# A change to a kernel

A Trainium2 kernel in Tile. Each change is traced through the code before it is run; then its result is given, and at the end why.

## The inputs

From the reference program:

~~~python
D_MODEL = 1024
BATCH = 1
SEQ = 1024
DEPTH = 1
HEAD_DIM = 64
ATTN_WIDTH = D_MODEL // 2
N_ATTN_HEADS = ATTN_WIDTH // HEAD_DIM
REC_WIDTH = D_MODEL - ATTN_WIDTH
REC_BLOCKS = 8
REC_BLOCK = REC_WIDTH // REC_BLOCKS
MIX_WIDTH = ATTN_WIDTH + REC_WIDTH
IN_WIDTH = 3 * ATTN_WIDTH + 2 * REC_WIDTH
REC_CONV = 4
LRU_C = 8.0
D_FF = 3 * D_MODEL
FFN_CONV = 3
WINDOW_DILATIONS = ((128, 1), (512, 4), (2048, 16))
BLOCK = 128
ROPE_THETA = 10000.0
EPS = 1e-6
NEG_INF = -1e30
kernel_name = "hybrid_dilated_attn_rglru_convffn"
_first_inputs = setup_inputs
_narrow_inputs = setup_inputs
~~~

The reference program's inputs, by name, type and shape:

~~~text
x: float32 [1, 1024, 1024]
positions: int32 [1, 1024]
g_mix: float32 [1, 1024]
w_in: float32 [1, 1024, 2560]
q_norm_g: float32 [1, 64]
k_norm_g: float32 [1, 64]
rec_conv_w: float32 [1, 4, 512]
rec_conv_b: float32 [1, 512]
w_rg: float32 [1, 8, 64, 64]
b_rg: float32 [1, 8, 64]
w_ig: float32 [1, 8, 64, 64]
b_ig: float32 [1, 8, 64]
lru_lambda: float32 [1, 512]
g_attn_out: float32 [1, 512]
g_rec_out: float32 [1, 512]
w_out: float32 [1, 1024, 1024]
g_ffn: float32 [1, 1024]
w_up: float32 [1, 1024, 6144]
ffn_conv_w: float32 [1, 3, 6144]
ffn_conv_b: float32 [1, 6144]
w_down: float32 [1, 3072, 1024]
~~~

## The kernel

This version passes the check below. Parts that the changes do not touch are left out, as marked.

~~~python
from contextlib import ExitStack
import concourse.bass as bass
import concourse.tile as tile
from concourse import mybir
from concourse._compat import with_exitstack
F32 = mybir.dt.float32
F32R = mybir.dt.float32r
I32 = mybir.dt.int32
AF = mybir.ActivationFunctionType
OP = mybir.AluOpType
AX = mybir.AxisListType
PSUM = bass.MemoryType.PSUM
P = 128
S = 1024
D = 1024
NK = D // P
NT = S // P
H = 8
HD = 64
W = 512
DFF = 3072
NF = DFF // P
EPS = 1e-6
MAGIC = 12582912.0
INV2PI = 0.15915494309189535
PI2_1 = 6.28125
PI2_2 = 0.0019350051879882812
PI2_3 = 3.019916050561733e-07
PI = 3.1415925
E1 = 2.718281828459045
V_GMIX, V_GFFN, V_GATT, V_GREC = 0, 8, 16, 20
V_RCW, V_RCB, V_BRG, V_BIG, V_LAM = 24, 40, 44, 48, 52
V_FCW, V_FCB = 56, 200
NVEC = 248
NW2 = 9
NRAW = 3
C_MASK, C_MID, C_ID, C_ONE, C_SEL, C_BLK, C_FREQ = 0, 512, 640, 768, 896, 1024, 1028
NCST = 1072
@with_exitstack
def layer_kernel(ctx, tc, xN, xP, pos, vec, qkg, cst, w_in, w_rg, w_ig, w_out, w_up, w_down, out):
    nc = tc.nc
    V, A, G, T = nc.vector, nc.scalar, nc.gpsimd, nc.tensor
    def pool(name, side="left", space=bass.MemoryType.SB):
        st = ctx.enter_context(ExitStack())
        p = st.enter_context(tc.tile_pool(name=name, bufs=1, space=space, side=side, reuse_waits="tile"))
        return p, st
    cp, _ = pool("cp")
    sp, _ = pool("sp")
    sp.tile([P, 8], F32, name="even")
    pw, _ = pool("pw")
    py, py_close = pool("py")
    dr = ctx.enter_context(tc.tile_pool(name="dr", bufs=1, space=bass.MemoryType.DRAM))
    edge, _ = pool("edge", "right")
    edge.tile([P, 120], F32, name="edge")
    pr, pr_close = pool("pr", "right")
    pa, pa_close = pool("pa", "right")
    pk, pk_close = pool("pk")
    ps, ps_close = pool("psA", space=PSUM)
    cur = [ps]
    nmm = [3]
    def big(p, tag, bufs, dt=F32):
        return p.tile([P, S], dt, name=tag, tag=tag, bufs=bufs)
    nw2 = [0]
    attn = [False]
    def w2():
        nw2[0] += 1
        second = nw2[0] % NW2 >= NW2 - 2 and not attn[0]
        t = pw.tile([P, 2, W], F32R, name="w2", tag="w2b" if second else "w2", bufs=2 if second else NW2 - 2)
        return t[:, 0, :], t[:, 1, :]
    def stg():
        return py.tile([P, 2, W], F32R, name="stg", tag="stg", bufs=2)
    def mm(name="mm"):
        return cur[0].tile([P, S], F32, name=name, tag="mm", bufs=nmm[0])
    def sm(name="sm"):
        return cur[0].tile([P, W], F32, name=name, tag="sm", bufs=2)
    def cols(n, name, bufs=2):
        return sp.tile([P, n], F32, name=name, tag=name, bufs=bufs)
    def load_piece(src):
        raw = pw.tile([P, W], F32, name="raw", tag="raw", bufs=NRAW)
        nc.sync.dma_start(out=raw, in_=src)
        return raw
    def split_piece(raw, get=None, eng=None):
        hi, lo = get or w2()
        A.activation(hi, raw, AF.Copy)
        (eng or V).tensor_tensor(lo, raw, hi.bitcast(F32), op=OP.subtract)
        return hi, lo
    def mm3(dst, wh, wl, xh, xl, first, last):
        T.matmul(dst, wh, xh, start=first, stop=False)
        T.matmul(dst, wh, xl, start=False, stop=False)
        T.matmul(dst, wl, xh, start=False, stop=last)
    CH = [slice(0, 512), slice(512, 1024)]
    def blocked(x):
        return x.rearrange("p (q r i) -> p q r i", r=4, i=32)
    def natural(x):
        return x.rearrange("p (q i r) -> p q r i", r=4, i=32)
    consts = cp.tile([P, NCST], F32, name="consts")
    onesr = cp.tile([P, P], F32R, name="onesr")
    vecs = cp.tile([P, NVEC], F32, name="vecs")
    qkgs = cp.tile([P, 2 * HD], F32, name="qkgs")
    posi = cp.tile([P, NT], I32, name="posi")
# ... lines 101 to 107 left out
    def vc(base, i):
        return vecs[:, base + i:base + i + 1]
    mh = cp.tile([P, 1], F32, name="mh")
    V.memset(mh, -0.5)
    warm = cp.tile([P, 1], F32, name="warm")
    A.activation(warm, mh, AF.Tanh)
    nc.sync.dma_start(out=vecs, in_=vec)
    def win_src(k, g):
        return w_in[k * P:(k + 1) * P, g * W:(g + 1) * W]
    xraw, wraw = [], []
    def load_x(k):
        x = big(pa, "xr", 4) if k < 4 else big(pr, "cv", 5)
        src = xP[k * P:(k + 1) * P, :]
        if k == 0:
            nc.sync.dma_start(out=x[:, CH[0]], in_=src[:, CH[0]])
            wraw.append(load_piece(win_src(k, 3)))
            nc.sync.dma_start(out=x[:, CH[1]], in_=src[:, CH[1]])
        else:
            nc.sync.dma_start(out=x, in_=src)
            if k in (3, 5):
                w = big(pr, "lt", 3).rearrange("p (a w) -> p a w", a=2)
                nc.sync.dma_start(out=w, in_=w_in[k * P:(k + 2) * P, 3 * W:4 * W].rearrange("(a p) w -> p a w", p=P))
                wraw.extend([w[:, 0, :], w[:, 1, :]])
            elif k not in (4, 6):
                wraw.append(load_piece(win_src(k, 3)))
        xraw.append(x)
    wz = big(pa, "ga", 4)
    V.memset(wz[:, 0:W], 0.0)
    wp = sm("warm")
    for _ in range(3):
        T.matmul(wp[:, 0:384], wz[:, 0:P], wz[:, 0:384], start=True, stop=True)
    for k in range(4):
        load_x(k)
    nc.sync.dma_start(out=consts, in_=cst)
    G.tensor_copy(onesr, ones)
    nc.sync.dma_start(out=qkgs, in_=qkg)
    nc.sync.dma_start(out=posi, in_=pos)
    def rstd_cols(src, n, scale, name, bufs=2):
        ms = cols(n, name + "_m", bufs)
        V.tensor_scalar(ms, src, scale, EPS, op0=OP.mult, op1=OP.add)
        r = cols(n, name, bufs)
        G.tensor_tensor(r, ms, mh.to_broadcast([P, n]), op=OP.pow)
        return r
    def stat_cols(s2, p=None):
        p = sm("stat") if p is None else p
        for t in range(NT):
            T.matmul(p[:, t:t + 1], s2[:, t * P:(t + 1) * P], ones[:, 0:1], start=True, stop=True)
        return p
    def dg_tile(dt=F32):
        return py.tile([P, W], dt, name="dg", tag="dg", bufs=2)
    def rows_of(r, dst, get=None, split=False):
        parts, dt, lhs = [r], F32, ones
        if split:
            rh = sp.tile([P, NT], F32R, name="rh", tag="rh", bufs=1)
            rl = cols(NT, "rlo", 1)
            V.tensor_copy(rh, r)
            V.tensor_tensor(rl, r, rh.bitcast(F32), op=OP.subtract)
            parts, dt, lhs = [rh.bitcast(F32), rl], F32R, onesr
        for c in range(2):
            p = (get or sm)("rows")
            for i, part in enumerate(parts):
# ... lines 169 to 171 left out
                T.matmul(p, lhs, dg, start=i == 0, stop=i == len(parts) - 1)
            A.activation(dst[:, CH[c]], p, AF.Copy)
    s2 = big(pa, "ga", 4)
    xh, xl = [], []
    for k in range(NK):
        xh.append(big(pk, "xa", 16, F32R))
        xl.append(big(pk, "xa", 16, F32R))
    wxr, wgr = [], []
    xr01 = [mm("xr0"), mm("xr1")]
    for k in range(NK):
        x = xraw[k]
        cs = CH if k == 0 else [slice(0, S)]
        for i, c in enumerate(cs):
            A.activation(xh[k][:, c], x[:, c], AF.Copy, scale=vc(V_GMIX, k))
            if i == 0:
                wxr.append(split_piece(wraw[k]))
            V.scalar_tensor_tensor(xl[k][:, c], x[:, c], vc(V_GMIX, k), xh[k][:, c].bitcast(F32),
                                   op0=OP.mult, op1=OP.subtract)
        if k + 4 < NK:
            load_x(k + 4)
# ... lines 192 to 195 left out
    for k in range(NK):
        if k == 0:
            A.activation(s2, xraw[k], AF.Square)
        else:
            sq = big(pa, "ga", 4)
            A.activation(sq, xraw[k], AF.Square)
            G.tensor_tensor(s2, s2, sq, op=OP.add)
    def proj_f(w, f, name):
        p = mm(name)
        for k in range(NK):
            for c in range(2):
                mm3(p[:, CH[c]], w[k][0][:, f * P:(f + 1) * P], w[k][1][:, f * P:(f + 1) * P],
                    xh[k][:, CH[c]], xl[k][:, CH[c]], k == 0, k == NK - 1)
        return p
    def rope_tables():
        n = NT * 32
        wk = big(pa, "ga", 4)
        ang, kf, r, c = (wk[:, i * n:(i + 1) * n] for i in range(4))
        posf = cols(NT, "posf", 1)
        V.tensor_copy(posf, posi)
        a3 = ang.rearrange("p (t j) -> p t j", j=32)
        V.tensor_tensor(a3, posf.unsqueeze(2).to_broadcast([P, NT, 32]),
                        freq.unsqueeze(1).to_broadcast([P, NT, 32]), op=OP.mult)
        V.tensor_scalar(kf, ang, INV2PI, MAGIC, op0=OP.mult, op1=OP.add)
        V.tensor_scalar(kf, kf, MAGIC, None, op0=OP.subtract)
        V.scalar_tensor_tensor(r, kf, -PI2_1, ang, op0=OP.mult, op1=OP.add)
        V.scalar_tensor_tensor(r, kf, -PI2_2, r, op0=OP.mult, op1=OP.add)
# ... lines 223 to 229 left out
        cos3 = kf.rearrange("p (t j) -> p t j", j=32)
        gs = cols(4 * HD, "gs", 1)
        V.tensor_scalar(gs[:, 0:64], qkgs[:, 0:64], -0.125, None, op0=OP.mult)
        V.tensor_copy(gs[:, 64:128], qkgs[:, 64:128])
        V.tensor_scalar(gs[:, 128:256], gs[:, 0:128], -1.0, None, op0=OP.mult)
        tabs = []
        for i in range(2):
# ... lines 237 to 239 left out
            def gb(o):
                return gs[:, o:o + 32].unsqueeze(1).to_broadcast([P, NT, 32])
            V.tensor_tensor(ta[:, :, 0:32], cos3, gb(i * 64), op=OP.mult)
            V.tensor_tensor(ta[:, :, 32:64], cos3, gb(i * 64 + 32), op=OP.mult)
            V.tensor_tensor(tb[:, :, 0:32], sin3, gb(128 + i * 64 + 32), op=OP.mult)
            V.tensor_tensor(tb[:, :, 32:64], sin3, gb(i * 64), op=OP.mult)
            tabs.append((ta, tb))
        return tabs
    gws = []
    for i, wsrc in enumerate((w_rg, w_ig)):
        gw = pw.tile([P, 4, P], F32, name="raw", tag="raw", bufs=NRAW)
# ... lines 251 to 254 left out
        gh, gl_ = (x.rearrange("p (f c) -> p f c", c=P) for x in (lambda t: (t[:, 0, :], t[:, 1, :]))(stg()))
        A.activation(gh, gw, AF.Copy)
        V.tensor_tensor(gl_, gw, gh.bitcast(F32), op=OP.subtract)
        gws.append((gh, gl_))
    pstat = stat_cols(s2)
    rcol = rstd_cols(pstat[:, 0:NT], NT, 1.0 / D, "rcol", 1)
    xr_ps = [xr01[0], xr01[1], proj_f(wxr, 2, "xr2")]
    rB = big(pa, "ga", 4)
# ... lines 263 to 268 left out
    base = cp.tile([P, 1], F32, name="base")
# ... lines 270 to 272 left out
    V.tensor_scalar(z, e1, 2.0, None, op0=OP.add)
    V.reciprocal(z, z)
    V.tensor_tensor(z, z, e1, op=OP.mult)
    V.tensor_tensor(z2, z, z, op=OP.mult)
    V.tensor_scalar(spt, z2, 1.0 / 17, 1.0 / 15, op0=OP.mult, op1=OP.add)
    for q in (13, 11, 9, 7, 5, 3, 1):
        V.tensor_tensor(spt, spt, z2, op=OP.mult)
        V.tensor_scalar(spt, spt, 1.0 / q, None, op0=OP.add)
    V.tensor_tensor(spt, spt, z, op=OP.mult)
    V.tensor_scalar(z, lam, -1.0, 0.0, op0=OP.mult, op1=OP.max)
    V.scalar_tensor_tensor(spt, spt, 2.0, z, op0=OP.mult, op1=OP.add)
    V.tensor_scalar(spt, spt, 2.0, None, op0=OP.mult)
# ... lines 285 to 292 left out
    def rec_evac(f, p):
        xs[f] = big(pa, "xr", 4)
        if f == 0:
            y = big(pr, "cv", 5)
            A.activation(y, p, AF.Copy)
            p = y
        V.tensor_tensor(natural(xs[f]), blocked(p), blocked(rB), op=OP.mult)
    def rec_conv(f):
        x, y = xs[f], big(pr, "cv", 5)
        A.activation(y, x, AF.Identity, bias=vc(V_RCB, f), scale=vc(V_RCW, 3 * 4 + f))
        for j in (1, 2, 3):
            V.scalar_tensor_tensor(y[:, j:], x[:, 0:S - j], vc(V_RCW, (3 - j) * 4 + f), y[:, j:],
                                   op0=OP.mult, op1=OP.add)
        hi, lo = big(pr, "cv", 5, F32R), big(pr, "cv", 5, F32R)
        A.activation(hi, y, AF.Copy)
        V.tensor_tensor(lo, y, hi.bitcast(F32), op=OP.subtract)
        xc[f] = (y, hi, lo)
    def rec_gates(f):
        y, hi, lo = xc[f]
        th = []
        for i in range(2):
            p = mm("gate")
            for c in range(2):
                mm3(p[:, CH[c]], gws[i][0][:, f, :], gws[i][1][:, f, :], hi[:, CH[c]], lo[:, CH[c]], True, True)
            t = big(pr, "lt", 3)
            A.activation(t, p, AF.Tanh, bias=hb[:, i * 4 + f:i * 4 + f + 1], scale=0.5)
            th.append(t)
        t, ti = th
        e = big(pr, "lt", 3)
        A.activation(e, t, AF.Exp, bias=ns4[:, f:f + 1], scale=ns4[:, f:f + 1])
        A.activation(t, t, AF.Tanh, bias=spt[:, f:f + 1], scale=spt[:, f:f + 1])
        A.activation(e, e, AF.Copy, bias=0.5, scale=0.5)
        V.scalar_tensor_tensor(ti, ti, 1.0, y, op0=OP.add, op1=OP.mult)
        V.tensor_tensor(e, e, t, op=OP.mult)
        A.activation(t, e, AF.Copy, bias=1.0, scale=-2.0)
        V.scalar_tensor_tensor(e, e, 1.0, e, op0=OP.subtract, op1=OP.mult)
        late[f] = (t, ti, e)
    def rec_scan(f):
        t, ti, e = late[f]
        A.activation(e, e, AF.Sqrt, scale=-1.0)
        V.tensor_tensor(ti, ti, e, op=OP.mult)
        V.tensor_tensor_scan(e, t, ti, 0.0, op0=OP.mult, op1=OP.add)
        A.activation(gl[f], gl[f], AF.Gelu_apprx_tanh)
        G.tensor_tensor(gl[f], gl[f], e, op=OP.mult)
    def gr_evac(f, p):
        g = big(py, "gl", 4)
        V.tensor_tensor(natural(g), blocked(p), blocked(rB), op=OP.mult)
        gl[f] = g
    def rec_norm():
# ... lines 342 to 347 left out
        pst = stat_cols(s2r)
        rr = rstd_cols(pst[:, 0:NT], NT, 1.0 / 512, "rrec", 1)
        rrB = big(pr, "cv", 5)
        rows_of(rr, rrB)
        for f in range(4):
            V.scalar_tensor_tensor(gl[f], gl[f], vc(V_GREC, f), rrB, op0=OP.mult, op1=OP.mult)
    def pieces(g):
        return [split_piece(load_piece(win_src(k, g)), eng=G if g == 1 and k % 2 else None) for k in range(NK)]
    def proj_t(w, tp, name):
        p = mm(name)
        for k in range(NK):
            for j in range(2):
                ts = slice((2 * tp + j) * P, (2 * tp + j + 1) * P)
                o = p[:, CH[j]]
                T.matmul(o, xh[k][:, ts], w[k][0], start=k == 0, stop=False)
                T.matmul(o, xl[k][:, ts], w[k][0], start=False, stop=False)
                T.matmul(o, xh[k][:, ts], w[k][1], start=False, stop=k == NK - 1)
        return p
    def qk_norm_rope(p, tp, tab, last=False):
        y, sq = big(pa, "xr", 4), big(pa, "ga", 4)
        for j in range(2):
            A.activation(y[:, CH[j]], p[:, CH[j]], AF.Copy, scale=rcol[:, 2 * tp + j:2 * tp + j + 1])
        A.activation(sq, y, AF.Square)
        y3 = y.rearrange("p (h d) -> p h d", d=HD)
        ss = cols(16, "ss")
        V.tensor_reduce(out=ss, in_=sq.rearrange("p (h d) -> p h d", d=HD), axis=AX.X, op=OP.add)
        r = rstd_cols(ss, 16, 1.0 / HD, "qkr")
        V.tensor_tensor(y3, y3, r.unsqueeze(2).to_broadcast([P, 16, HD]), op=OP.mult)
        ta, tb = tab
        for j in range(2):
# ... lines 378 to 383 left out
            V.tensor_tensor(yj, yj, ta[:, t:t + 1, :].to_broadcast([P, H, HD]), op=OP.mult)
        (V if last else G).tensor_tensor(y, y, sq, op=OP.add)
        return y
    stores = {n: [dr.tile([P, 2, S], F32R, name=f"{n}{f}") for f in range(4)] for n in "kq"}
    def to_feature(ys, half, name, get=None, bank=None, before=None):
        for f in range(4):
            if before:
                before(f)
            p = (bank or sm)("tr")
            for j in range(4):
                T.transpose(p[:, j * P:(j + 1) * P], ys[j // 2][:, (j % 2) * W + f * P:(j % 2) * W + (f + 1) * P], ident)
            st = (get or stg)()
            A.activation(st[:, 0, :], p, AF.Copy)
            V.tensor_tensor(st[:, 1, :], p, st[:, 0, :].bitcast(F32), op=OP.subtract)
            nc.scalar.dma_start(out=stores[name][f][:, :, CH[half]].bitcast(F32), in_=st.bitcast(F32))
    vs = [None] * NT
    def v_evac(p, t):
        v = big(pr, "cv" if t < 5 else "lt", 5 if t < 5 else 3, F32R).rearrange("p (h d) -> p h d", d=P)
        r = rcol[:, t:t + 1]
        pv_ = p.rearrange("p (h d) -> p h d", d=HD)
        A.activation(v[:, :, 0:HD], pv_, AF.Copy, scale=r)
        V.scalar_tensor_tensor(v[:, :, HD:P], pv_, r, v[:, :, 0:HD].bitcast(F32), op0=OP.mult, op1=OP.subtract)
        vs[t] = v
# ... lines 407 to 454 left out
    def split_big(src, hi, lo, g=None, eng=None):
        if g is None:
            A.activation(hi, src, AF.Copy)
            (eng or V).tensor_tensor(lo, src, hi.bitcast(F32), op=OP.subtract)
        else:
            A.activation(hi, src, AF.Copy, scale=g)
            V.scalar_tensor_tensor(lo, src, g, hi.bitcast(F32), op0=OP.mult, op1=OP.subtract)
    mixr = []
    x2d = [dr.tile([P, S], F32, name=f"x2d{t}") for t in range(NT)]
    def wo_src(f, c):
        return w_out[f * P:(f + 1) * P, c * W:(c + 1) * W]
    def wo_tile():
        return pb.tile([P, W], F32, name="wo", tag="wo", bufs=1)
    st3 = {}
    def stacks(h):
        f, r = h // 2, slice((h % 2) * 64, (h % 2 + 1) * 64)
        if h < 2:
            st3[h] = [big(pk, "xa", 16, F32R) if h else big(pq, "se", 3, F32R) for _ in range(3)]
            G.memset(st3[h][2][64:128, :].bitcast(F32), 0.0)
        qs, kd, kl = st3[h % 2]
        nc.gpsimd.dma_start(out=kd[0:64, :], in_=stores["k"][f][r, 0, :])
        nc.gpsimd.dma_start(out=kd[64:128, :], in_=stores["k"][f][r, 0, :])
        nc.gpsimd.dma_start(out=kl[0:64, :], in_=stores["k"][f][r, 1, :])
        nc.gpsimd.dma_start(out=qs[0:64, :], in_=stores["q"][f][r, 0, :])
        nc.gpsimd.dma_start(out=qs[64:128, :], in_=stores["q"][f][r, 1, :])
        return qs, kd, kl
    def tp_tile():
        return pb.tile([P, W], F32, name="t", tag="t", bufs=3)
    def swap_in(src):
        x = cols(16, "sx", 3)
        V.tensor_tensor(x.rearrange("p (c b) -> p c b", b=4), src.unsqueeze(2).to_broadcast([P, 4, 4]),
                        blk.unsqueeze(1).to_broadcast([P, 4, 4]), op=OP.mult)
        return x
    def swap_mm(x):
        p = tp_tile()
        T.matmul(p[:, 0:16], sel, x, start=True, stop=True)
        return p
    def swap_out(p):
        y = cols(16, "sy", 3)
        V.tensor_tensor(y.rearrange("p (c b) -> p c b", b=4), p[:, 0:16].rearrange("p (c b) -> p c b", b=4),
                        blk.unsqueeze(2).to_broadcast([P, 4, 4]), op=OP.mult)
        d = cols(4, "sd", 6)
        V.tensor_reduce(out=d, in_=y.rearrange("p (c b) -> p b c", b=4), axis=AX.X, op=OP.add)
        return d
    K0 = [0, 0, 0, 0, 3, 4, 4, 4]
    UNITS = [None, (0, 1), (2,), (3,), (4, 5), (6,), (7,)]
    GROUPS = [[(q, 0) for q in range(4)], [(q, 1) for q in range(1, 4)], [(2, 2), (3, 2), (3, 3), (4, 3)],
# ... lines 502 to 504 left out
    def head_start(h):
        if h % 2 == 0:
            ls[h // 2] = cols(16, "l")
        qm = pw.tile([P, W], F32R, name="qm", tag="raw", bufs=NRAW)
        (A.copy if h < 3 else G.tensor_copy)(qm.rearrange("p (r q i) -> p q r i", r=4, i=32), blocked(sts[h][0][:, CH[1]]))
        hd[h] = {"loc": {}, "nm": cols(8, "nm", 3), "nmm": cols(4, "nmm", 3), "lm": cols(4, "lm", 3), "qm": qm}
    def score(h, u):
        d = hd[h]
        qs, kd, kl = sts[h]
        p = pb.tile([P, W], F32, name="s", tag="s", bufs=2)
# ... lines 515 to 529 left out
    def mask_min(h, u):
        d = hd[h]
        p = d.pop(("s", u))
        x = pq.tile([P, W], F32, name="p", tag="pmid" if u == 0 else "p", bufs=2 if u == 0 else 6)
# ... lines 534 to 547 left out
    def all_min(h, u):
        if u >= 4:
            d = hd[h]
            q0, q1 = UNITS[u][0], UNITS[u][-1] + 1
            V.tensor_tensor(d["nm"][:, q0:q1], d["nm"][:, q0:q1], d["nmb"][:, q0 - 4:q1 - 4], op=OP.min)
    def row_exp(h, u):
        d = hd[h]
        for qb in UNITS[u]:
            x, c0, n = d["loc"][qb]
            i = qb * 2 + h % 2
            A.activation(x[:, c0:c0 + n], x[:, c0:c0 + n], AF.Exp, bias=d["nm"][:, qb:qb + 1], scale=-1.0,
                         accum_out=ls[h // 2][:, i:i + 1])
    def mid_exp(h, r):
        d = hd[h]
        c = slice(r * P, (r + 1) * P)
        A.activation(d["pm"][:, c], d["pm"][:, c], AF.Exp, bias=d["nmc"][:, r:r + 1], scale=-1.0,
                     accum_out=d["lm"][:, r:r + 1])
    def turn(h, g):
        d = hd[h]
        p = tp_tile()
        for n, (q, k) in enumerate(GROUPS[g]):
            x, c0 = (d["pm"], k * P) if q is None else (d["loc"][q][0], d["loc"][q][1] + (k - K0[q]) * P)
            T.transpose(p[:, n * P:(n + 1) * P], x[:, c0:c0 + P], ident)
        d["t", g] = p
    def p_hi(h, g):
        d, n = hd[h], len(GROUPS[g]) * P
        d["x", g] = w2()
        A.activation(d["x", g][0][:, 0:n], d["t", g][:, 0:n], AF.Copy)
    def p_lo(h, g):
        d, n = hd[h], len(GROUPS[g]) * P
        hi, lo = d["x", g]
        V.tensor_tensor(lo[:, 0:n], d.pop(("t", g))[:, 0:n], hi[:, 0:n].bitcast(F32), op=OP.subtract)
    def p_v(h, g):
        d = hd[h]
        def pv(k, g, a, n, c0, first=False, last=False):
            for m in range(2):
                T.matmul(d["o"][:, c0:c0 + n], vs[k][:, h, :], d["x", g][m][:, a:a + n],
                         start=first and m == 0, stop=last and m == 1)
        if g in (0, 3):
            d["o"] = pb.tile([P, W], F32, name="o", tag="o", bufs=2)
# ... lines 588 to 607 left out
    def out_copy(h):
        t = pw.tile([P, W], F32, name="ot", tag="raw", bufs=NRAW)
        A.activation(t[0:64, :], hd[h]["o"][64:128, :], AF.Copy)
        hd[h]["ot"] = (hd[h]["o"], t)
    def out_add(h, c):
        f, i = h // 2, h % 2
        o, t = hd[h].pop("ot")
        if i == 0 and c == 0:
            af[f] = big(pk, "xa", 16)
        V.tensor_tensor(natural(af[f][i * 64:(i + 1) * 64, CH[c]]), blocked(o[0:64, :]), blocked(t[0:64, :]), op=OP.add)
    def swap_l(h):
        lb = swap_out(hd[h]["x3"])
        l4 = ls[h // 2].rearrange("p (q i) -> p i q", i=2)[:, h % 2, 4:8]
        V.tensor_tensor(l4, l4, lb, op=OP.add)
    lbs = {}
    def inv_l(f, cs=range(2)):
        if cs[0] == 0:
            lbs["r"] = cols(16, "rl")
            V.reciprocal(lbs["r"], ls[f])
        rl = lbs["r"]
        for c in cs:
            lbs[c] = dg_tile()
            V.tensor_copy(lbs[c].rearrange("p (a d) -> p a d", d=HD), rl[:, c * 8:(c + 1) * 8].unsqueeze(2).to_broadcast([P, 8, HD]))
    def inv_turn(c):
        p = tp_tile()
        for j in range(4):
            T.transpose(p[:, j * P:(j + 1) * P], lbs[c][:, j * P:(j + 1) * P], ident)
        lbs[c] = p
    def inv_mul(f, c):
        a = natural(af[f][:, CH[c]])
        V.tensor_tensor(a, a, blocked(lbs.pop(c)), op=OP.mult)
    def inv_sq(f, c):
        if f == 0:
            if c == 0:
                s2a.append(big(pk, "xa", 16))
            A.activation(s2a[0][:, CH[c]], af[f][:, CH[c]], AF.Square)
        else:
            sq = dg_tile()
            A.activation(sq, af[f][:, CH[c]], AF.Square)
            G.tensor_tensor(s2a[0][:, CH[c]], s2a[0][:, CH[c]], sq, op=OP.add)
    def mix_r(f):
        mixr.append((big(pk, "xa", 16, F32R), big(pk, "xa", 16, F32R)))
        A.activation(mixr[f][0], gl[f], AF.Copy)
    def mix_r_lo(f):
        V.tensor_tensor(mixr[f][1], gl[f], mixr[f][0].bitcast(F32), op=OP.subtract)
    def mix_a(f):
        n = 2 * f
        t = [big(pr, "cv" if n + m < 5 else "lt", 5 if n + m < 5 else 3, F32R) for m in range(2)]
        mixa.append(t)
        split_big(af[f], *t, g=vc(V_GATT, f))
    fl = {}
    fw, fraw = {}, {}
    def fill_weights(c, f):
        fraw[c, f] = load_piece(wo_src(4 + f, c))
    def fill_weights2(c, f):
        t = pw.tile([P, 2, W], F32, name="wr", tag="w2", bufs=NW2 - 2)
        for i in range(2):
            nc.sync.dma_start(out=t[:, i, :], in_=wo_src(4 + f + i, c))
            fraw[c, f + i] = t[:, i, :]
    def fill_split(c, f):
        t = big(py, "gl", 4, F32R)
        fw[f] = split_piece(fraw.pop((c, f)), (t[:, 0:W], t[:, W:2 * W]))
    def fill_load(n):
        c, t = divmod(n, NT)
        fl[n] = pq.tile([P, W], F32, name="xf", tag="xf", bufs=2)
        nc.sync.dma_start(out=fl[n], in_=xN[t * P:(t + 1) * P, CH[c]])
    def fill_mm(n, part):
        t = n % NT
        if part == 0:
            fl["p", n] = wo_tile() if n < 14 else pb.tile([P, W], F32, name="wf", tag="s", bufs=2)
        for i in range(4 * part, 4 * part + 4):
            f, m = divmod(i, 3)
            x, w = ((0, 0), (1, 0), (0, 1))[m]
            T.matmul(fl["p", n], mixr[f][x][:, t * P:(t + 1) * P], fw[f][w], start=i == 0, stop=i == 11)
    def fill_add(n):
        c, t = divmod(n, NT)
        x = fl.pop(n)
        V.tensor_tensor(x, x, fl.pop(("p", n)), op=OP.add)
        nc.sync.dma_start(out=x2d[t][:, CH[c]], in_=x)
    fo, wa = {}, {}
    def wa_load(f, c):
        wa[f, c] = load_piece(wo_src(f, c))
    def wa_split(f, c):
        t = pw.tile([P, 2, W], F32R, name="wa", tag="w2b", bufs=2) if (f, c) in ((2, 1), (3, 1)) else None
        wa[f, c] = split_piece(wa[f, c], t is not None and (t[:, 0, :], t[:, 1, :]))
    def wo_mm(p, t, f, c):
        w = wa[f, c]
        ts = slice(t * P, (t + 1) * P)
        for m, (x, k) in enumerate(((0, 0), (1, 0), (0, 1))):
            T.matmul(p, mixa[f][x][:, ts], w[k], start=f == 0 and m == 0, stop=f == 3 and m == 2)
    def first_mm(i, f, c):
        if (i, c) not in fo:
            fo[i, c] = pb.tile([P, W], F32, name="wa", tag=("s", "o" if c else "wo")[i == 0], bufs=2 if i or c else 1)
        wo_mm(fo[i, c], i, f, c)
    v4 = []
    def v_stream():
        ps4 = [tp_tile(), wo_tile()] + [pb.tile([P, W], F32, name="o", tag="o", bufs=2) for _ in range(2)]
        ps4 = [ps4[i] for i in (0, 2, 3, 1)]
        for k in range(NK):
            for j in (1, 2, 3, 0):
                ts = slice((4 + j) * P, (5 + j) * P)
                for n, (x, w) in enumerate(((xh[k], wv[k][0]), (xl[k], wv[k][0]), (xh[k], wv[k][1]))):
                    T.matmul(ps4[j], x[:, ts], w, start=k == 0 and n == 0, stop=k == NK - 1 and n == 2)
                    yield
        v4.extend(ps4)
    def run(gen, n):
        for _ in range(n):
            if next(gen, 0) == 0:
                break
    yv = []
    def y_load(r):
        y = stg() if r < 2 else pw.tile([P, 2, W], F32R, name="yv", tag="w2b", bufs=2)
        y = y.rearrange("p a w -> p (a w)")
        for k in range(4):
            nc.gpsimd.dma_start(out=y[32 * k:32 * (k + 1), :], in_=vs[k][32 * r:32 * (r + 1)].rearrange("p h d -> p (h d)"))
        yv.append(y.rearrange("p (h d) -> p h d", d=P))
    NS, V0, VN = 7, 51, 5
    ENG = {mybir.EngineType.PE, mybir.EngineType.DVE, mybir.EngineType.Activation, mybir.EngineType.Pool}
    vgen = v_stream()
    with tc.manual_schedule(engines={mybir.EngineType.PE}):
        to_feature(ys, 1, "q", lambda: big(pa, "ga", 4, F32R).rearrange("p (a w) -> p a w", a=2),
                   lambda n: tp_tile(), lambda f: run(vgen, (3, 0, 3, 3)[f]))
    pa_close.close()
    pq, pq_close = pool("pq", "right")
    pq.tile([P, W], F32, name="p", tag="p", bufs=6)
    pq.tile([P, W], F32, name="p", tag="pmid", bufs=2)
    with tc.manual_schedule(engines=ENG):
# ... lines 735 to 737 left out
        for step in range(-NS, H * NS):
# ... lines 739 to 789 left out
            if rest and t == 0:
                fill_add(2 * R - 1)
            hu = (R, 6) if t == 0 else (n, t - 1)
            if 0 <= hu[0] < H:
                mask_min(*hu)
# ... lines 795 to 825 left out
            if rest and R % 2 == 0:
                f = R // 2 - 1
                if t == 2:
                    inv_l(f, range(2) if R == 6 else [0])
                if t == 4 or t == 5 and R == 6:
                    inv_mul(f, t - 4)
# ... lines 832 to 878 left out
        R = H - 1
# ... lines 880 to 914 left out
        wa_split(3, 1)
        ra = rstd_cols(pstat[:, 0:NT], NT, 1.0 / 512, "ra", 1)
        for i in range(2):
            first_mm(i, 2, 1)
        for i in range(2):
            for c in range(2):
                first_mm(i, 3, c)
    attn[0] = False
    pk_close.close()
    pq_close.close()
    py_close.close()
    HK, AR = NK // 2, 6
    B11, B21, B22, T1, T2, T3, T4 = range(7)
    px, px_close = pool("px")
    th = {i: [px.tile([P, HK, W], F32R, name=f"t{n}{i}") for n in "hl"] for i in (B11, B21, T2, T1, T3, B22)}
    pt, pt_close = pool("pt")
    t4 = pt.tile([P, HK, W], F32, name="t4")
    x2f = [dr.tile([P, S], F32, name=f"x2f{t}") for t in range(NT)]
    def xh_tile(name):
        return pt.tile([P, S], F32, name=name, tag="xh", bufs=3)
    def col(t):
        return slice(t % HK * P, (t % HK + 1) * P)
    def wo_in(t):
        x = xh_tile("x2")
        nc.sync.dma_start(out=x, in_=x2d[t])
        return x
    def wo_out(t, x, ps2):
        h = xh_tile("h2")
        for c in range(2):
            V.scalar_tensor_tensor(x[:, CH[c]], ps2[c], ra[:, t:t + 1], x[:, CH[c]], op0=OP.mult, op1=OP.add)
        ss = cols(1, "ssf")
        A.activation(h, x, AF.Square, accum_out=ss)
        nc.scalar.dma_start(out=x2f[t], in_=x)
        rf = rstd_cols(ss, 1, 1.0 / D, "rf")
        A.activation(h, x, AF.Copy, scale=rf)
        return h
    def put(i, src, t):
        hi, lo = (x[:, :, col(t)] for x in th[i])
        A.activation(hi, src, AF.Copy)
        V.tensor_tensor(lo, src, hi.bitcast(F32), op=OP.subtract)
    def tb(tag, name):
        pl, n = (pw, NRAW) if tag == "raw" else (pt, 3)
        return pl.tile([P, W], F32, name=name, tag=tag, bufs=n).rearrange("p (k s) -> p k s", k=HK)
    def turned(h, half, tag):
        p = bank("tr")
        for k in range(HK):
            T.transpose(p[:, k * P:(k + 1) * P], h[:, (half * HK + k) * P:(half * HK + k + 1) * P], ident)
        b = tb(tag, "b")
        g = vecs[:, V_GFFN + half * HK:V_GFFN + (half + 1) * HK].unsqueeze(2).to_broadcast([P, HK, P])
        V.tensor_tensor(b, p.rearrange("p (k s) -> p k s", k=HK), g, op=OP.mult)
        return b
    def minus(out, a, i, t, first=True):
        hi, lo = (x[:, :, col(t)].bitcast(F32) for x in th[i])
        for x in (hi, lo):
            G.tensor_tensor(out, a, x, op=OP.subtract)
            a = out
    def right_factors(h, t):
        if t < HK:
            put(B11, turned(h, 0, "raw"), t)
            put(B21, turned(h, 1, "bt"), t)
            return
        b12, b22 = turned(h, 0, "raw"), turned(h, 1, "raw")
        t1 = tb("bt", "t1")
        minus(t1, b12, B11, t)
        put(B22, b22, t)
        t3 = tb("bt", "t3")
        V.tensor_tensor(t3, b22, b12, op=OP.subtract)
        t2 = tb("raw", "t2")
        V.tensor_tensor(t2, b22, t1, op=OP.subtract)
        put(T2, t2, t)
        put(T1, t1, t)
        put(T3, t3, t)
        minus(t4[:, :, col(t)], t2, B21, t)
    ORDER = (0, 1, 4, 2, 5, 3, 6, 7)
    xi = [wo_in(0), wo_in(1)]
    hs = [wo_out(0, xi[0], [fo[0, 0], fo[0, 1]])]
    xi.append(wo_in(ORDER[2]))
    hs.append(wo_out(1, xi[1], [fo[1, 0], fo[1, 1]]))
    psb_close.close()
    ps, ps_close = pool("psC", space=PSUM)
    def bank(name):
        return ps.tile([P, W], F32, name=name, tag="bk", bufs=8)
    for n in range(NT):
        if n + 2 < NT:
            p = [bank("wo") for _ in range(2)]
            for f in range(4):
                for c in range(2):
                    wo_mm(p[c], ORDER[n + 2], f, c)
        right_factors(hs[n], ORDER[n])
        if n + 2 < NT:
            if n + 3 < NT:
                xi.append(wo_in(ORDER[n + 3]))
            hs.append(wo_out(ORDER[n + 2], xi[n + 2], p))
    pr_close.close()
    pt_close.close()
    pm, pm_close = pool("pm", "right")
    pm.tile([P, W], F32, name="aw", tag="ar", bufs=AR)
    th[T4] = [pm.tile([P, HK, W], F32R, name=f"t{n}6") for n in "hl"]
    A.activation(th[T4][0], t4, AF.Copy, scale=-1.0)
    V.scalar_tensor_tensor(th[T4][1], t4, -1.0, th[T4][0].bitcast(F32), op0=OP.mult, op1=OP.subtract)
    pu, pu_close = pool("pu")
    g_d = [dr.tile([P, S], F32, name=f"g{ft}") for ft in range(NF)]
    P1, P2, P3, P4, P5, P6, P7 = range(1, 8)
    RIGHT = {P1: B11, P2: B21, P3: B22, P4: T4, P5: T1, P6: T2, P7: T3}
    aw, ws, acc, us = {}, {}, {}, {}
    def load_w(i, n):
        c, up = n % 2, n // 2
        a = (pw if up else pm).tile([P, W], F32, name="aw", tag="raw" if up else "ar", bufs=NRAW if up else AR)
        nc.sync.dma_start(out=a, in_=w_up[up * NF + i, :, CH[c]])
        return a
    def left_factor(i, n):
        a = aw.setdefault(i, [])
        if n in (P1, P2):
            a.append(load_w(i, len(a)))
        if n == P6:
            a11, a12 = a
            a21, a22 = (load_w(i, 2 + j) for j in range(2))
            s1 = pw.tile([P, W], F32, name="s1", tag="raw", bufs=NRAW)
            G.tensor_tensor(s1, a21, a22, op=OP.add)
            G.tensor_tensor(a21, a11, a21, op=OP.subtract)
            V.tensor_tensor(a11, s1, a11, op=OP.subtract)
            V.tensor_tensor(a12, a12, a11, op=OP.subtract)
            aw[i] = {P6: a11, P3: a12, P7: a21, P4: a22, P5: s1}
        ws[i, n] = split_piece(a[-1] if n in (P1, P2) else aw[i][n])
    def product(i, n):
        b = {P1: "y", P6: "y", P7: "y", P4: "y", P2: "x", P5: "z", P3: "z"}[n]
        first = n in (P1, P2, P5)
        if first:
            acc[i, b] = bank(b)
        wh, wl = ws.pop((i, n))
        xh_, xl_ = th[RIGHT[n]]
        for k in range(HK):
            q = slice(k * P, (k + 1) * P)
            for m, (w, x) in enumerate(((wh, xh_), (wh, xl_), (wl, xh_))):
                T.matmul(acc[i, b], w[:, q], x[:, k, :], start=first and k == 0 and m == 0,
                         stop=k == HK - 1 and m == 2, skip_group_check=not first)
    def u_tile():
        return pu.tile([P, S], F32, name="u", tag="u", bufs=4)
    def after(i, n):
        y, x, z = (acc.get((i, b)) for b in "yxz")
        if n == P1:
            us[i] = [u_tile()]
        if n == P7:
            us[i].append(u_tile())
        u1, u2 = (us[i] + [None])[:2]
        if n == P1:
            A.activation(u1[:, CH[0]], y, AF.Copy)
        if n == P2:
            V.tensor_tensor(u1[:, CH[0]], u1[:, CH[0]], x, op=OP.add)
        if n == P6:
            A.activation(u1[:, CH[1]], y, AF.Copy)
        if n == P7:
            A.activation(u2[:, CH[1]], y, AF.Copy)
            V.tensor_tensor(u2[:, CH[1]], u2[:, CH[1]], z, op=OP.add)
        if n == P4:
            A.activation(u2[:, CH[0]], y, AF.Copy)
        if n == P3:
            V.tensor_tensor(u1[:, CH[1]], u1[:, CH[1]], z, op=OP.add)
    def ffn_conv(u, ft):
        y = pu.tile([P, S], F32, name="yg", tag="yg", bufs=2) if ft < NF else pm.tile([P, S], F32, name="yu")
        A.activation(y, u, AF.Identity, bias=vc(V_FCB, ft), scale=vc(V_FCW, 2 * 48 + ft))
        for j in (1, 2):
            V.scalar_tensor_tensor(y[:, j:], u[:, 0:S - j], vc(V_FCW, (2 - j) * 48 + ft), y[:, j:],
                                   op0=OP.mult, op1=OP.add)
        return y
    def gated(i):
        u1, u2 = us.pop(i)
        yu = ffn_conv(u2, NF + i)
        yg = ffn_conv(u1, i)
        A.activation(yg, yg, AF.Gelu_apprx_tanh)
        G.tensor_tensor(yg, yg, yu, op=OP.mult)
        nc.gpsimd.dma_start(out=g_d[i], in_=yg)
    def step_up(i, n):
        if i < NF:
            left_factor(i, n)
            product(i, n)
            after(i, n)
    AHEAD = 3
    for i in range(AHEAD):
        step_up(i, P1)
        step_up(i, P2)
    for i in range(NF):
        for d, n in ((0, P6), (0, P5), (0, P7), (1, P1), (0, P4), (1, P2), (0, P3)):
            if d == 0 or i + 1 >= AHEAD:
                step_up(i + d, n)
        gated(i)
    pm_close.close()
    pu_close.close()
    px_close.close()
    pd, _ = pool("pd")
    pd.tile([P, W], F32, name="gr", tag="gr", bufs=6)
    pd.tile([P, W], F32, name="dr", tag="dr", bufs=6)
    pd.tile([P, 2, W], F32, name="gs", tag="gs", bufs=8)
    SETS = [range(a, b) for a, b in ((0, 2), (2, 4), (4, 8), (8, 12), (12, 16), (16, 20), (20, 24))]
    def down_load(hh, ft):
        g = pd.tile([P, W], F32, name="gr", tag="gr", bufs=6)
        nc.sync.dma_start(out=g, in_=g_d[ft][:, CH[hh]])
        ws2 = []
        for c in range(2):
            r = pd.tile([P, W], F32, name="dr", tag="dr", bufs=6)
            nc.sync.dma_start(out=r, in_=w_down[ft * P:(ft + 1) * P, CH[c]])
            ws2.append(r)
        gs_ = pd.tile([P, 2, W], F32R, name="gs", tag="gs", bufs=8)
        split_piece(g, (gs_[:, 0, :], gs_[:, 1, :]))
        for c in range(2):
            w = None
            if (hh, ft) >= (0, 4):
                t = pd.tile([P, 2, W], F32R, name="wd", tag="wd", bufs=14)
                w = t[:, 0, :], t[:, 1, :]
            ws2[c] = split_piece(ws2[c], w)
        return gs_, ws2
    for hh in range(2):
        dn = {}
        for fts in SETS:
            ld = {ft: down_load(hh, ft) for ft in fts}
            for j in range(HK):
                for c in range(2):
                    if fts[0] == 0:
                        dn[j, c] = bank("dn")
                    for ft in fts:
                        gs_, ww = ld[ft]
                        q = slice(j * P, (j + 1) * P)
                        for m, (x, k) in enumerate(((0, 0), (1, 0), (0, 1))):
                            T.matmul(dn[j, c], gs_[:, x, q], ww[c][k], start=ft == 0 and m == 0,
                                     stop=ft == NF - 1 and m == 2)
                    if fts[-1] == NF - 1:
                        t = hh * HK + j
                        x = pd.tile([P, W], F32, name="xo", tag="xo", bufs=4)
                        nc.sync.dma_start(out=x, in_=x2f[t][:, CH[c]])
                        V.tensor_tensor(x, x, dn[j, c], op=OP.add)
                        nc.scalar.dma_start(out=out[t * P:(t + 1) * P, CH[c]], in_=x)
def _consts():
    import numpy as np
    c = np.zeros((P, NCST), np.float32)
    s = np.arange(S)
    tok = s // P * P + s % 32 * 4 + s % P // 32
    def logc(delta):
        cnt = ((delta >= 0) & (delta <= 128)).astype(np.int64)
        cnt += (delta >= 0) & (delta <= 512) & (delta % 4 == 0)
        cnt += (delta >= 0) & (delta <= 2048) & (delta % 16 == 0)
        return np.where(cnt > 0, -np.log(np.maximum(cnt, 1)), 1e30)
    c[:, C_MASK:C_MASK + 4 * P] = logc(tok[384:512, None] - tok[None, 0:512])
    g = np.arange(P)
    mid = logc(512 + 4 * (g[:, None] - g[None, :]))
    mid[0:32, 96:128] = 1e30
    c[:, C_MID:C_MID + P] = mid
    c[:, C_SEL:C_SEL + P] = g[:, None] % 32 == g[None, :] % 32
    c[:, C_BLK:C_BLK + 4] = g[:, None] // 32 == np.arange(4)[None, :]
    c[:, C_ID:C_ID + P] = np.eye(P)
    c[:, C_ONE:C_ONE + P] = 1.0
    c[:, C_FREQ:C_FREQ + 32] = (np.float32(10000.0) ** (-np.arange(32, dtype=np.float32) / np.float32(32)))[None, :]
    return c
def kernel(**inputs):
    import numpy as np
    import concourse.bacc as bacc
    from concourse.bass_utils import run_bass_kernel_spmd
    a = {k: np.asarray(v) for k, v in inputs.items()}
    def col(v):
        v = v.reshape(-1, P)
        return np.ascontiguousarray(v.T)
    vec = np.concatenate([
        col(a["g_mix"][0]), col(a["g_ffn"][0]), col(a["g_attn_out"][0]), col(a["g_rec_out"][0]),
        col(a["rec_conv_w"][0]), col(a["rec_conv_b"][0]), col(a["b_rg"][0]), col(a["b_ig"][0]),
        col(a["lru_lambda"][0]), col(a["ffn_conv_w"][0]), col(a["ffn_conv_b"][0])], axis=1)
    qkg = np.broadcast_to(np.concatenate([a["q_norm_g"][0], a["k_norm_g"][0]])[None, :], (P, 2 * HD))
    ins = {
        "xN": a["x"][0],
        "xP": a["x"][0].T.reshape(D, NT, 32, 4).transpose(0, 1, 3, 2).reshape(D, S),
        "pos": a["positions"][0].reshape(NT, 32, 4).transpose(0, 2, 1).reshape(NT, P).T,
        "vec": vec,
        "qkg": qkg,
        "cst": _consts(),
        "w_in": a["w_in"][0],
        "w_rg": a["w_rg"][0],
        "w_ig": a["w_ig"][0],
        "w_out": a["w_out"][0],
        "w_up": a["w_up"][0].reshape(8, P, 48, P).transpose(2, 1, 0, 3).reshape(48, P, 1024),
        "w_down": a["w_down"][0],
    }
    ins = {k: np.ascontiguousarray(v) for k, v in ins.items()}
    nc = bacc.Bacc("TRN2", target_bir_lowering=False, num_devices=1)
    arrays, args = {}, []
    for k, v in ins.items():
        arrays[f"in_{k}_dram"] = v
        args.append(nc.dram_tensor(f"in_{k}_dram", v.shape, mybir.dt.from_np(v.dtype), kind="ExternalInput").ap())
    args.append(nc.dram_tensor("out_0_dram", (S, D), F32, kind="ExternalOutput").ap())
    with tile.TileContext(nc, schedule_with_timeline_sim=True) as tc:
        layer_kernel(tc, *args)
    r = run_bass_kernel_spmd(nc, [arrays], core_ids=[0])
    return np.ascontiguousarray(r.results[0]["out_0_dram"])[None]
~~~

## The check

Each version is built for the chip and then run in the instruction-level simulator with its race detector on. The run must end, and the outputs must be finite and agree with the reference within bounds. A version can fail by a data race, a semaphore race, a deadlock, NaN or inf, wrong values, a read of memory that it has not written, or a refusal by the build. The simulator fills memory that was never written with NaN and refuses most reads of bytes that still belong to an earlier tile. Tile gives a tile its slot at its first write; tiles of one tag take their slots in the order in which the code first writes them, while other ready work may be reordered; a deadlock over slots is found when the kernel is built. The race detector takes semaphore waits and drains, with what follows from them, as order. Queue order serves between TensorE's matmuls and transposes, except in the row-tile case below; on another engine it does not order a compute instruction's write after an earlier compute instruction's read, whatever the distance. It also counts as data races, when nothing orders them, two engines on one PSUM bank and 32-partition quadrant, reads included; two matmuls from different row tiles of one tiling mode into one bank and quadrant; and two Pool instructions in which different Q7 cores both read or both write the same 16 partitions, the cores being counted from each operand's start partition. A wait on an engine's compute instruction covers its earlier compute instructions. Most reads of SBUF or PSUM bytes last written under another tensor's name are refused, padding included.

## Change 1, to the kernel above

~~~diff
--- before.py
+++ after.py
@@ -32,8 +32,8 @@
 V_RCW, V_RCB, V_BRG, V_BIG, V_LAM = 24, 40, 44, 48, 52
 V_FCW, V_FCB = 56, 200
 NVEC = 248
-NW2 = 9
-NRAW = 3
+NW2 = 11
+NRAW = 5
 C_MASK, C_MID, C_ID, C_ONE, C_SEL, C_BLK, C_FREQ = 0, 512, 640, 768, 896, 1024, 1028
 NCST = 1072
 @with_exitstack
@@ -992,30 +992,12 @@
     hs.append(wo_out(1, xi[1], [fo[1, 0], fo[1, 1]]))
     psb_close.close()
     ps, ps_close = pool("psC", space=PSUM)
-    def bank(name):
-        return ps.tile([P, W], F32, name=name, tag="bk", bufs=8)
-    for n in range(NT):
-        if n + 2 < NT:
-            p = [bank("wo") for _ in range(2)]
-            for f in range(4):
-                for c in range(2):
-                    wo_mm(p[c], ORDER[n + 2], f, c)
-        right_factors(hs[n], ORDER[n])
-        if n + 2 < NT:
-            if n + 3 < NT:
-                xi.append(wo_in(ORDER[n + 3]))
-            hs.append(wo_out(ORDER[n + 2], xi[n + 2], p))
-    pr_close.close()
-    pt_close.close()
-    pm, pm_close = pool("pm", "right")
-    pm.tile([P, W], F32, name="aw", tag="ar", bufs=AR)
-    th[T4] = [pm.tile([P, HK, W], F32R, name=f"t{n}6") for n in "hl"]
-    A.activation(th[T4][0], t4, AF.Copy, scale=-1.0)
-    V.scalar_tensor_tensor(th[T4][1], t4, -1.0, th[T4][0].bitcast(F32), op0=OP.mult, op1=OP.subtract)
-    pu, pu_close = pool("pu")
+    def bank(name, tag="z"):
+        return ps.tile([P, W], F32, name=name, tag=tag, bufs=2 if tag == "z" else 3)
     g_d = [dr.tile([P, S], F32, name=f"g{ft}") for ft in range(NF)]
     P1, P2, P3, P4, P5, P6, P7 = range(1, 8)
     RIGHT = {P1: B11, P2: B21, P3: B22, P4: T4, P5: T1, P6: T2, P7: T3}
+    AHEAD = 3
     aw, ws, acc, us = {}, {}, {}, {}
     def load_w(i, n):
         c, up = n % 2, n // 2
@@ -1025,8 +1007,13 @@
     def left_factor(i, n):
         a = aw.setdefault(i, [])
         if n in (P1, P2):
+            if i < AHEAD:
+                ws[i, n] = split_piece(load_piece(w_up[i, :, CH[n == P2]]))
+                return
             a.append(load_w(i, len(a)))
         if n == P6:
+            if i < AHEAD:
+                a.extend(load_w(i, j) for j in range(2))
             a11, a12 = a
             a21, a22 = (load_w(i, 2 + j) for j in range(2))
             s1 = pw.tile([P, W], F32, name="s1", tag="raw", bufs=NRAW)
@@ -1040,7 +1027,7 @@
         b = {P1: "y", P6: "y", P7: "y", P4: "y", P2: "x", P5: "z", P3: "z"}[n]
         first = n in (P1, P2, P5)
         if first:
-            acc[i, b] = bank(b)
+            acc[i, b] = bank(b, b)
         wh, wl = ws.pop((i, n))
         xh_, xl_ = th[RIGHT[n]]
         for k in range(HK):
@@ -1048,6 +1035,37 @@
             for m, (w, x) in enumerate(((wh, xh_), (wh, xl_), (wl, xh_))):
                 T.matmul(acc[i, b], w[:, q], x[:, k, :], start=first and k == 0 and m == 0,
                          stop=k == HK - 1 and m == 2, skip_group_check=not first)
+    ENGS = {mybir.EngineType.PE}
+    with tc.manual_schedule(engines=ENGS):
+        for n in range(NT):
+            if n + 2 < NT:
+                p = [bank("wo", b) for b in "yx"]
+                for f in range(4):
+                    for c in range(2):
+                        wo_mm(p[c], ORDER[n + 2], f, c)
+            if n == NT - 3:
+                for m in (P1, P2):
+                    left_factor(0, m)
+            right_factors(hs[n], ORDER[n])
+            if n + 2 < NT:
+                if n + 3 < NT:
+                    xi.append(wo_in(ORDER[n + 3]))
+                hs.append(wo_out(ORDER[n + 2], xi[n + 2], p))
+            i = n - (NT - 3)
+            if i >= 0:
+                for m in (P1, P2):
+                    product(i, m)
+                if i + 1 < AHEAD:
+                    for m in (P1, P2):
+                        left_factor(i + 1, m)
+    pr_close.close()
+    pt_close.close()
+    pm, pm_close = pool("pm", "right")
+    pm.tile([P, W], F32, name="aw", tag="ar", bufs=AR)
+    th[T4] = [pm.tile([P, HK, W], F32R, name=f"t{n}6") for n in "hl"]
+    A.activation(th[T4][0], t4, AF.Copy, scale=-1.0)
+    V.scalar_tensor_tensor(th[T4][1], t4, -1.0, th[T4][0].bitcast(F32), op0=OP.mult, op1=OP.subtract)
+    pu, pu_close = pool("pu")
     def u_tile():
         return pu.tile([P, S], F32, name="u", tag="u", bufs=4)
     def after(i, n):
@@ -1089,44 +1107,52 @@
             left_factor(i, n)
             product(i, n)
             after(i, n)
-    AHEAD = 3
+    early = {}
+    def down_load(hh, ft):
+        pre = hh == 0 and ft < 2
+        pl, tg, n = (pm, "ar", AR) if pre else (pd[0], "gr", 6)
+        g = pl.tile([P, W], F32, name="gr", tag=tg, bufs=n)
+        nc.sync.dma_start(out=g, in_=g_d[ft][:, CH[hh]])
+        ws2 = []
+        for c in range(2):
+            r = pl.tile([P, W], F32, name="dr", tag=tg if pre else "dr", bufs=n)
+            nc.sync.dma_start(out=r, in_=w_down[ft * P:(ft + 1) * P, CH[c]])
+            ws2.append(r)
+        gs = w2() if pre else None
+        if not pre:
+            t = pd[0].tile([P, 2, W], F32R, name="gs", tag="gs", bufs=8)
+            gs = t[:, 0, :], t[:, 1, :]
+        split_piece(g, gs)
+        for c in range(2):
+            w = None
+            if (hh, ft) >= (0, 4):
+                t = pd[0].tile([P, 2, W], F32R, name="wd", tag="wd", bufs=14)
+                w = t[:, 0, :], t[:, 1, :]
+            ws2[c] = split_piece(ws2[c], w)
+        return gs, ws2
+    pd = []
     for i in range(AHEAD):
-        step_up(i, P1)
-        step_up(i, P2)
+        after(i, P1)
+        after(i, P2)
     for i in range(NF):
         for d, n in ((0, P6), (0, P5), (0, P7), (1, P1), (0, P4), (1, P2), (0, P3)):
             if d == 0 or i + 1 >= AHEAD:
                 step_up(i + d, n)
+            if i == NF - 1 and n in (P5, P7):
+                early[n == P7] = down_load(0, n == P7)
         gated(i)
     pm_close.close()
     pu_close.close()
     px_close.close()
-    pd, _ = pool("pd")
-    pd.tile([P, W], F32, name="gr", tag="gr", bufs=6)
-    pd.tile([P, W], F32, name="dr", tag="dr", bufs=6)
-    pd.tile([P, 2, W], F32, name="gs", tag="gs", bufs=8)
+    pd.append(pool("pd")[0])
+    for tag, n in (("gr", 6), ("dr", 6)):
+        pd[0].tile([P, W], F32, name=tag, tag=tag, bufs=n)
+    pd[0].tile([P, 2, W], F32, name="gs", tag="gs", bufs=8)
     SETS = [range(a, b) for a, b in ((0, 2), (2, 4), (4, 8), (8, 12), (12, 16), (16, 20), (20, 24))]
-    def down_load(hh, ft):
-        g = pd.tile([P, W], F32, name="gr", tag="gr", bufs=6)
-        nc.sync.dma_start(out=g, in_=g_d[ft][:, CH[hh]])
-        ws2 = []
-        for c in range(2):
-            r = pd.tile([P, W], F32, name="dr", tag="dr", bufs=6)
-            nc.sync.dma_start(out=r, in_=w_down[ft * P:(ft + 1) * P, CH[c]])
-            ws2.append(r)
-        gs_ = pd.tile([P, 2, W], F32R, name="gs", tag="gs", bufs=8)
-        split_piece(g, (gs_[:, 0, :], gs_[:, 1, :]))
-        for c in range(2):
-            w = None
-            if (hh, ft) >= (0, 4):
-                t = pd.tile([P, 2, W], F32R, name="wd", tag="wd", bufs=14)
-                w = t[:, 0, :], t[:, 1, :]
-            ws2[c] = split_piece(ws2[c], w)
-        return gs_, ws2
     for hh in range(2):
         dn = {}
         for fts in SETS:
-            ld = {ft: down_load(hh, ft) for ft in fts}
+            ld = {ft: early[ft] if hh == 0 and ft in early else down_load(hh, ft) for ft in fts}
             for j in range(HK):
                 for c in range(2):
                     if fts[0] == 0:
@@ -1135,11 +1161,11 @@
                         gs_, ww = ld[ft]
                         q = slice(j * P, (j + 1) * P)
                         for m, (x, k) in enumerate(((0, 0), (1, 0), (0, 1))):
-                            T.matmul(dn[j, c], gs_[:, x, q], ww[c][k], start=ft == 0 and m == 0,
+                            T.matmul(dn[j, c], gs_[x][:, q], ww[c][k], start=ft == 0 and m == 0,
                                      stop=ft == NF - 1 and m == 2)
                     if fts[-1] == NF - 1:
                         t = hh * HK + j
-                        x = pd.tile([P, W], F32, name="xo", tag="xo", bufs=4)
+                        x = pd[0].tile([P, W], F32, name="xo", tag="xo", bufs=4)
                         nc.sync.dma_start(out=x, in_=x2f[t][:, CH[c]])
                         V.tensor_tensor(x, x, dn[j, c], op=OP.add)
                         nc.scalar.dma_start(out=out[t * P:(t + 1) * P, CH[c]], in_=x)
@@ -1192,7 +1218,7 @@
         "w_down": a["w_down"][0],
     }
     ins = {k: np.ascontiguousarray(v) for k, v in ins.items()}
-    nc = bacc.Bacc("TRN2", target_bir_lowering=False, num_devices=1)
+    nc = bacc.Bacc("TRN2", target_bir_lowering=False, num_devices=1, dynamic_dma_scratch_size=4096)
     arrays, args = {}, []
     for k, v in ins.items():
         arrays[f"in_{k}_dram"] = v
~~~

### Trace

1. The diff, hunk by hunk.
 - Constants: `NW2` 9→11 and `NRAW` 3→5. Tag `w2` goes from 7 to 9 slots, `raw` from 3 to 5, `w2b` stays at 2, and the modulus in `w2()` changes.
 - PSUM pool psC: `bank` loses its single tag `bk` with 8 slots and gains `tag="z"`, with 2 slots for `z` and 3 for any other tag. The n loop and the pm/pu opening move down.
 - `left_factor`: for i < 3, P1 and P2 load through `load_piece` into `raw`; P6 loads all four pieces.
 - `product`: `acc[i, b] = bank(b, b)`.
 - The n loop returns under `manual_schedule` for PE, with wo banks on tags y and x and products at n = 5, 6, 7.
 - `down_load` moves up: ft 0 and 1 of hh 0 use pm's `ar` and `w2()`; `pd` becomes a list; `early` is filled at i = NF-1.
 - The down loop takes `early` entries, indexes `gs_[x][:, q]`, and uses `pd[0]`.
 - Bacc gets `dynamic_dma_scratch_size=4096`.

2. Space. A `w2` tile is 2×512×4 = 4096 bytes per partition, so two more cost 8192. A `raw` tile is 2048 bytes, so two more cost 4096. The growth is 12288 bytes. The Trainium skill's SBUF page gives a 16 KiB per-partition descriptor carveout; 16384 − 4096 = 12288 is what the smaller scratch returns. The two amounts are equal, so the balance is that of the kernel before. PSUM is 2 + 3 + 3 = 8 banks of 2 KiB, which is exactly the memory.

3. Does the smaller scratch overflow on the Pool queue? The Pool DMAs move whole rows: `g_d[i]` stores 128 rows of 4 KiB, `stacks` loads 64 rows, `y_load` 32 rows. These make a few descriptors per engine. The printed lines show no many-piece pattern there.

4. Does the new modulus starve `w2b` or `w2` in attention? If the five weight groups make 40 calls with v last, calls 33 to 40 give 0 to 7 mod 11, all below 9, so eight v pieces lie in `w2`, one of nine slots being free. With modulus 9 six of seven were taken, also leaving one. Later requests then meet pieces 0, 1, 2 in order, released no later than before. The group order is partly in lines left out, so this closes only on that assumption.

5. The wo loop on PE. Trips n = 0..5 take one y and one x bank each. At n = 3 the fourth y tile needs trip 0's slot, read by `wo_out` inside trip 0. At n = 5 the sixth takes trip 2's slot. `product(0, P1)` is the seventh y and takes trip 3's slot; i = 1 and i = 2 take those of trips 4 and 5, both read by `wo_out` earlier in code. `turned` uses z: two tiles per trip, each read by the multiply right behind it. No slot waits on later PE work.

6. Are B11 and B21 complete before `product(0, P1)` at n = 5? `ORDER` is (0, 1, 4, 2, 5, 3, 6, 7), so trips 0 to 5 process tokens 0, 1, 4, 2, 5, 3. Token tiles 0..3 have all gone through `put(B11...)` and `put(B21...)`, the last in `right_factors(hs[5], 3)`, printed above the product. The operand is fully written.

7. `w2` slots for the early pieces: the six `wa` pieces in `w2` and two in `w2b` are last read by `wo_mm` of trip 5, which PE meets before any product. `left_factor(0, ...)` stands after that `wo_mm` in code. The splits can therefore wait without a cycle.

8. The FFN loop. y holds acc for i = 0, 1, 2 after the n loop, and `after(i, P1)` reads each before its P6 adds. At i = 2, `step_up(3, P1)` needs y of i = 0, whose last read is `after(0, P4)` in i = 0. x of i = 0 is released by `after(0, P2)`. z serves P5 and P3 of one i, with its last reads at P7 and P3; two slots cover consecutive i. The `u` ring follows the earlier pattern.

9. `early`: at i = 23, `early[n == P7]` uses keys False and True, equal to 0 and 1. `down_load(0, True)` indexes `g_d[1]` and rows 128:256. Both g tiles were stored by `gated(0)` and `gated(1)`. The six loads fit `ar`'s six slots once the P6 weight pieces are done, and the six splits go to `w2()`. In the down loop `gs_[x][:, q]` matches the pair that `down_load` now returns.

10. Which `bank` call, besides `bank("tr")` in `turned`, was not given a tag? The down loop's line `dn[j, c] = bank("dn")` lies between the last two kernel hunks: one ends on `if fts[0] == 0:` and the next begins on `gs_, ww = ld[ft]`. Old lines 1133 and 1134 are untouched. So `dn` now falls on the default `tag="z"` with `bufs=2`, where it formerly had 8 slots of `bk`.

11. How many dn tiles live together? `SETS[0]` is range(0, 2) and the only set with `fts[0] == 0`. In that set j = 0..3 and c = 0..1 create eight tiles. Each is accumulated in all seven sets (`stop=ft == NF - 1`) and read only where `fts[-1] == NF - 1`, by `V.tensor_tensor(x, x, dn[j, c], ...)`. So dn[0,0] and dn[0,1] hold both z slots until ft = 23 is done.

12. Could reordering finish dn[0,0] first, so that dn[1,0] gets its slot? That would need all 24 `ld` entries while dn[1,0] is unwritten. ft 0 and 1 are in `w2`; `gs` has 8 slots, so ft 2..9 fill it. ft 10's `gs` needs ft 2's, which is released only after all eight dn have used ft 2, dn[1,0] among them. dn[1,0] needs a z slot from dn[0,0] or dn[0,1], which need ft 23, hence ft 10. The cycle is closed: dn[1,0] → dn[0,0] or dn[0,1] → ft 10's gs → ft 2's release → dn[1,0]. The three banks each of x and y do not help, since they belong to other tags.

13. Weighing. The wo and product overlap, the operand coverage and the space sum hold on the printed lines; only step 4 leans on hidden ones. Step 12 is certain on every order the scheduler may choose: eight long-lived accumulators on two slots. The build should stop with a deadlock over PSUM slots at the third dn tile, before any simulation.

Verdict before the run: it deadlocks (chance of passing: 3 in 100).

### Result

The version deadlocked.

~~~text
DeadlockException: Deadlock detected!
Tile dn_8079 (needed by I-8080, InstMatmult from kernel.py::1164) is waiting for a slot of tag 'z' of pool 'psC' (bufs=2); all of that tag's slots are held by dn_8065, dn_8072.
Tile xo_8959 (needed by I-8960, InstDMACopy from kernel.py::1169) is waiting for a slot of tag 'xo' (without tag= or offset=, a tile's tag is its name) of pool 'pd' (bufs=4); all of that tag's slots are held by xo_8895, xo_8911, xo_8927, xo_8943.
Tile gr_8667 (needed by I-8668, InstDMACopy from kernel.py::1115) is waiting for a slot of tag 'gr' (without tag= or offset=, a tile's tag is its name) of pool 'pd' (bufs=6); all of that tag's slots are held by gr_8385, gr_8400, gr_8511, gr_8526, gr_8541, gr_8556.
Tile gs_8391 (needed by I-8392, InstActivation from kernel.py::84) is waiting for a slot of tag 'gs' (without tag= or offset=, a tile's tag is its name) of pool 'pd' (bufs=8); all of that tag's slots are held by gs_8127, gs_8142, gs_8205, gs_8220, gs_8235, gs_8250, gs_8361, gs_8376.
Tile wd_8409 (needed by I-8410, InstActivation from kernel.py::84) is waiting for a slot of tag 'wd' (without tag= or offset=, a tile's tag is its name) of pool 'pd' (bufs=14); all of that tag's slots are held by wd_8208, wd_8211, wd_8223, wd_8226, wd_8238, wd_8241, wd_8253, wd_8256, wd_8364, wd_8367, wd_8379, wd_8382, wd_8394, wd_8397.
Tile dr_8543 (needed by I-8544, InstDMACopy from kernel.py::1119) is waiting for a slot of tag 'dr' (without tag= or offset=, a tile's tag is its name) of pool 'pd' (bufs=6); all of that tag's slots are held by dr_8402, dr_8404, dr_8513, dr_8515, dr_8528, dr_8530.
If the tiles on a line above must be live at the same time, raise bufs= for their tag or give some of them another tag.
  line 1227, in kernel: with tile.TileContext(nc, schedule_with_timeline_sim=True) as tc:
~~~

## Trying a fix

Steps 10 to 12 found it: dn_8079, written at line 1164, waits for tag 'z' of 'psC' (bufs=2), held by dn_8065 and dn_8072. The untouched `bank("dn")` took the default tag. A repair must supply eight slots; z, x and y together have them.

~~~diff
--- before.py
+++ after.py
@@ -1157,5 +1157,5 @@
                 for c in range(2):
                     if fts[0] == 0:
-                        dn[j, c] = bank("dn")
+                        dn[j, c] = bank("dn", "yyyxxxzz"[2 * j + c])
                     for ft in fts:
                         gs_, ww = ld[ft]
~~~

The string gives y and x three accumulators each and z two, exactly their slots, eight banks in all. Earlier holders end with FFN reads, and in the second half each tag waits only for first-half additions. The six early splits and five products of i = 23 take eleven `w2()` calls, matching nine plus two slots. The deadlock may have hidden a value or race fault after scheduling, but the printed lines suggest none. Chance of passing: 88 in 100.

The patched version passed the check.

The run confirms that the eight `dn` tiles fit the slots of y, x and z; the patched version was not run on a chip. The patch cures the fault for the check and keeps all of the change. Another place to mend would be to close `psC` before the down loop and open an eight-slot PSUM pool in its stead, since `psC` takes all eight banks. The smaller scratch and the larger rings passed only together, so no run proves either alone.

## Why change 1 failed

The rule, from the code and the message: tiles that live at the same time need as many slots in their own tag, and free slots of another tag do not serve them. In the kernel before, `bufs=8` on the single tag `bk` gave each of the eight accumulators its bank.

On a chip. The build stops while the instructions are being ordered, so no program exists and nothing reaches a chip.

The trace in hindsight. Steps 10 to 12 decided it, and they hold: the untouched `bank("dn")` call, eight long-lived tiles and the ninth `gs`.

Step 7's "the six `wa` pieces in `w2` and two in `w2b`" is not shown in full: the printed `wa_split` sends (2, 1) and (3, 1) to `w2b`, and the other six call `w2()`, which is sure to give `w2` only while `attn[0]` is true; that setting lies in lines left out. Step 13 is therefore wrong that only step 4 leans on hidden lines.

Step 9's "once the P6 weight pieces are done" is not enough for the sixth `ar` load. The second piece of i = 23 still holds a slot until `left_factor(23, P3)` splits it later in the code, so the sixth load waits for that slot or for one of ft 0's three, whose pieces are split earlier in the code.

Step 4 assumed a count of 40 calls. The pass of the patched version bears out that the larger rings of step 2 fit, and it agrees with steps 3, 5, 6, 8 and 9 for the simulator.

To carry over. When a pool's single tag is split into several with a default, list every call that still takes the default and compare the number of its tiles live together with that tag's `bufs`.
